# A change to a kernel

A Trainium2 kernel in raw Bass. Each change is traced through the code before it is run; then its result is given, and at the end why.

## The inputs

From the reference program:

~~~python
D_MODEL = 1024
BATCH = 1
SEQ = 512
DEPTH = 2
DEC_BATCH = 8
DEC_SEQ = 1
PAST_LEN = 2048
PAGE_SIZE = 128
N_MIXERS = 2
N_GMLP = (DEPTH + 1) // 2
N_ATT = DEPTH // 2
CHUNK = 128
GMLP_WIDTH = 2 * D_MODEL
GMLP_GROUPS = 8
GMLP_GROUP_DIM = GMLP_WIDTH // GMLP_GROUPS
N_HEADS = 16
HEAD_DIM = D_MODEL // N_HEADS
N_KV_HEADS = 4
GROUP = N_HEADS // N_KV_HEADS
IDX_HEADS = 8
IDX_DIM = 64
TOPK_MAX = 256
Q_BLOCK = 128
ROPE_THETA = 10000.0
IDX_SCALE = (IDX_DIM ** -0.5) * (IDX_HEADS ** -0.5)
ATT_SIZES = (N_HEADS * HEAD_DIM, N_KV_HEADS * HEAD_DIM, N_KV_HEADS * HEAD_DIM,
             IDX_HEADS * IDX_DIM, IDX_DIM, IDX_HEADS)
ATT_PROJ = sum(ATT_SIZES)
PEER_HEADS = 8
N_KEYS = 128
N_EXPERTS = N_KEYS * N_KEYS
PEER_TOPK = 16
PEER_KEY_DIM = 256
PEER_HALF = PEER_KEY_DIM // 2
PEER_BLOCK = 128
EPS = 1e-6
kernel_name = "gmlp_dsa_peer_hybrid_step"
~~~

The reference program's inputs, by name, type and shape:

~~~text
x_prompt: float32 [1, 512, 1024]
x_sample: float32 [8, 1, 1024]
cache_k: float32 [1, 160, 128, 4, 64]
cache_v: float32 [1, 160, 128, 4, 64]
cache_idx_k: float32 [1, 160, 128, 64]
page_table: int32 [8, 16]
norm_mix_g: float32 [2, 1024]
norm_ffn_g: float32 [2, 1024]
gmlp_w_in: float32 [1, 1024, 4096]
gmlp_v_g: float32 [1, 2048]
gmlp_w_s: float32 [1, 8, 128, 128]
gmlp_b_s: float32 [1, 8, 128]
gmlp_w_out: float32 [1, 2048, 1024]
att_w_in: float32 [1, 1024, 2120]
att_q_norm_g: float32 [1, 64]
att_k_norm_g: float32 [1, 64]
att_idx_k_norm_g: float32 [1, 64]
att_w_out: float32 [1, 1024, 1024]
peer_w_q: float32 [2, 1024, 2048]
peer_sub_k1: float32 [2, 128, 128]
peer_sub_k2: float32 [2, 128, 128]
peer_u: float32 [2, 16384, 1024]
peer_v: float32 [2, 16384, 1024]
~~~

## The kernel

This version passes the check below. Parts that the changes do not touch are left out, as marked.

~~~python
import math
from contextlib import ExitStack
import numpy as np
import concourse.bass as bass
from concourse import mybir
F32 = mybir.dt.float32
F32R = mybir.dt.float32r
BF16 = mybir.dt.bfloat16
U32 = mybir.dt.uint32
I32 = mybir.dt.int32
ALU = mybir.AluOpType
ACT = mybir.ActivationFunctionType
AX = mybir.AxisListType.X
P = 128
D = 1024
KC = D // P
TP, TS = 512, 8
T = TP + TS
HT = T // 2
NB = 5
BLOCK = [(b * P, P) for b in range(4)] + [(TP, TS)]
# ... lines 22 to 25 left out
NHEAD, NKV, HD, IH = 16, 4, 64, 8
PH, NK, TOPK = 8, 128, 16
# ... lines 28 to 36 stand in the diff
          ("att", 20), ("ao", 8), ("q1", HTN), ("s1", NK), ("y1", NK)]
BASE = {}
N_SLABS = 0
for _name, _n in PHASES:
    BASE[_name] = N_SLABS
    N_SLABS += _n
LEN = dict(PHASES)
DVE_TILES = {}
_t = 0
for _name, _n in PHASES:
    DVE_TILES[_name] = _t
# ... lines 48 to 52 left out
        self.at = 0
    def up(self, by=1):
        self.at = self.at + by
        return by
# ... lines 57 to 73 left out
def build(nc, a, outs, layers=2):
    LAST_L = layers - 1
    stop_slab = N_SLABS if layers == 2 else BASE["att"]
    es = ExitStack()
    with es:
        def sem(name):
            return es.enter_context(nc.semaphore(name))
        START = 16512
        def at(name, shape, dt, offset):
            assert offset + int(np.prod(shape[1:])) * mybir.dt.size(dt) <= 212800, (name, offset)
            return nc.alloc_sbuf_tensor_at(name, shape, dt, offset=START + offset)
        place = [0]
        def sb(name, shape, dt=F32):
            t = at(name, shape, dt, place[0])
            place[0] += (int(np.prod(shape[1:])) * mybir.dt.size(dt) + 31) // 32 * 32
            return t
        x = sb("x", [P, KC, T])
        h_at = place[0]
        h_hi = sb("h_hi", [P, KC, T], F32R)
        h_lo = sb("h_lo", [P, KC, T], F32R)
# ... lines 94 to 96 left out
        w_lo = [sb(f"w_lo{r}", [P, KC, P], F32R) for r in range(2)]
        ident = sb("ident", [P, P])
        ones = sb("ones", [P, P])
        gains = sb("gains", [P, 4, KC])
# ... lines 101 to 106 stand in the diff
        rms = sb("rms", [P, T])
        rstd = sb("rstd", [P, T])
        top = place[0]
        def region(start=None):
            p = [top if start is None else start]
            def take(name, shape, dt=F32):
                t = at(name, shape, dt, p[0])
                p[0] += (int(np.prod(shape[1:])) * mybir.dt.size(dt) + 31) // 32 * 32
                take.end = p[0]
                return t
            take.end = p[0]
            return take
        take = region()
# ... lines 120 to 138 left out
        take = region()
# ... lines 140 to 150 left out
        topv = take("topv", [P, PH, TOPK])
        topd = take("topd", [P, PH, TOPK])
        topp = take("topp", [P, PH, TOPK], U32)
        row = take("row", [P, 2, PH, TOPK], U32)
# ... lines 155 to 162 stand in the diff
        topvS = take("topvS", [P, 1, TOPK])
        topdS = take("topdS", [P, 1, TOPK])
        toppS = take("toppS", [P, 1, TOPK], U32)
        rowS = take("rowS", [P, 2, 1, TOPK], U32)
# ... lines 167 to 169 left out
        expert = take("expert", [P, TOPK], U32)
# ... lines 171 to 186 stand in the diff
        workS = at("workS", [P, 2, P], F32, rms_at + 1024)
        cworkS = at("cworkS", [P, 1, TOPK * TOPK], F32, rms_at + 1024)
# ... lines 189 to 201 stand in the diff
        qi_at = take.end
# ... lines 203 to 234 left out
        take = region(max(after_tiles, again_take.end))
# ... lines 236 to 269 left out
        tied = at("tied", [P, SK], F32, h_at)
# ... lines 271 to 278 stand in the diff
        loaded, x_loaded = sem("loaded"), sem("x_loaded")
# ... lines 280 to 289 left out
        dve_step, act_step = sem("dve_step"), sem("act_step")
        gate_exp_in, gate_exp_done = sem("gate_exp_in"), sem("gate_exp_done")
        route_done, routeT_done = sem("route_done"), sem("routeT_done")
        slotT_done, hot_done, gate_mm = sem("slotT_done"), sem("hot_done"), sem("gate_mm")
        gate_taken = sem("gate_taken")
        gate_stored = [sem(f"gate_stored{r}") for r in range(2)]
        act_stored = [sem(f"act_stored{r}") for r in range(2)]
        group_loaded = [sem(f"group_loaded{r}") for r in range(2)]
        y_mult, y_hi_done, y_lo_done = sem("y_mult"), sem("y_hi_done"), sem("y_lo_done")
        qS_done, s_sc_done, s_sc_taken = sem("qS_done"), sem("s_sc_done"), sem("s_sc_taken")
        h_rows_done, h_rows_taken = sem("h_rows_done"), sem("h_rows_taken")
        s_gate_in, s_gate_done, expert_done = sem("s_gate_in"), sem("s_gate_done"), sem("expert_done")
# ... lines 302 to 307 stand in the diff
        rms_h_done, rope_done = sem("rms_h_done"), sem("rope_done")
# ... lines 309 to 327 left out
                "k": lambda j: kT2[:, j, :], "v": lambda j: vA[:, j, :], "q": lambda j: qA[:, j, :]}
# ... lines 329 to 335 stand in the diff
            def load(n, r):
                sp.dma_start(raw[r][:], a["slabs"][n].rearrange("p (c m) -> p c m", c=KC)).then_inc(
                    raw_loaded[r], 16)
            sp.dma_start(x[:], a["xT"]).then_inc(x_loaded, 16)
            for r in range(4):
                load(r, r)
            def next_load(q, r):
                sp.wait_ge(hi_done, q * 4 + (r - 3))
                sp.wait_ge(lo_done, q * 4 + (r - 3))
# ... lines 345 to 349 left out
            def peer_loads(l, last):
                q0 = BASE[f"s{l}"] // 4
                H0 = l * 2 * NG
                done = [0]
                def step(q, r):
                    next_load(q + (q0 + 1), r)
                    n = q * 4 + r
                    sp.wait_ge(acc_free_act, n + (l * NK + 3))
                    sp.dma_start(act_d[l][n], gelu[:, r % 2, :]).then_inc(act_stored[r % 2], 16)
                def steps(count):
                    with sp.Fori(done[0] // 4, (done[0] + count) // 4, 1) as q:
                        for r in range(4):
                            step(q, r)
                    done[0] += count
                def store_gates(chunk, cpar, taken):
# ... lines 365 to 379 stand in the diff
                return sp.value_load(table[0:1, bass.ds(b * PAGES + u * UNIT + j, 1)], min_val=0, max_val=NPOOL - 1)
            loads(4, BASE["s0"] + 4)
            peer_loads(0, min(stop_slab, BASE["ao"] + 4))
            if layers == 2:
                sp.wait_ge(att_loaded, 16 * N_ATT)
                with sp.Fori(0, NU, 1) as u:
                    for b in range(0, TS, 2):
                        sp.wait_ge(unit_used, u * TS + (b + 1))
                        for j in range(UNIT):
                            sp.dma_start(unit[b % 4][:, j, :], a["ck"][bass.ds(page(b, u, j), 1)].squeeze(0)).then_inc(
# ... lines 390 to 399 left out
        def _(pe):
            def slab(n, r, par, m_hi, m_lo, start=True, stop=True, free=None, made=None):
# ... lines 402 to 414 left out
                last.then_inc(slab_done, 1)
            def dense(n, r, par, m_hi, m_lo, free, made=None):
                pe.wait_ge(hi_done, n + 1)
                pe.wait_ge(lo_done, n + 1)
# ... lines 419 to 425 stand in the diff
            def norm(k):
# ... lines 427 to 490 left out
            def linear(phase, k=None):
                def steps(i, made=None):
                    for r in range(4):
                        slab(i + (BASE[phase] + r), r % 2, r % 2, hh, hl,
                             free=(acc_free_dve, i + (DVE_TILES[phase] + r + 1)), made=made if r == 0 else None)
# ... lines 496 to 499 left out
            def peer(l):
                base = BASE[f"s{l}"]
                done = [0]
                def s_slab(i, k):
                    dense(i + (base + k), k % 2, k % 2, hh, hl, free=(acc_free_act, i + (ACT_TILES[f"s{l}"] + k + 1)))
                def s_only(count):
                    with pe.Fori(done[0], done[0] + count, 2) as i:
                        s_slab(i, 0)
                        s_slab(i, 1)
                    done[0] += count
                def gates(half, par):
                    pe.wait_ge(hot_done, half + 1)
# ... lines 512 to 518 left out
                H0 = l * 2 * NG
                pe.wait_ge(acc_free_dve, DVE_TILES[f"q{l}"] + HTN + 2)
# ... lines 521 to 531 stand in the diff
                    if b == 3:
# ... lines 533 to 539 stand in the diff
                        pe.wait_ge(gate_taken, 2 * (H0 + b * P // HG) + 2)
                        pe.wait_ge(slotT_done, B)
                    for j in range(4):
                        for k in range(4):
                            ht = 4 * j + k
                            last = pe.matmul(misc[0:w, j, k * P:(k + 1) * P], qT[:, ht, t0:t0 + w],
                                             subk[:, 2 * l + ht % 2, :], start=True, stop=True)
                        last.then_inc(score_done, 1)
                    if b == 0:
                        pe.wait_ge(s_sc_taken, l + 1)
# ... lines 550 to 564 stand in the diff
                def y_group(j, par):
                    for c in range(GRP):
                        m_hi = lambda k: y_hi[par][:, k, :]
                        m_lo = lambda k: y_lo[par][:, k, :]
                        if c == 0:
# ... lines 570 to 578 stand in the diff
                n_rot = [0]
                D0 = DVE_TILES["att"]
# ... lines 581 to 620 left out
                for k in range(STEPS):
# ... lines 622 to 630 left out
                    for half in range(2):
                        rows = slice(half * HD, (half + 1) * HD)
# ... lines 633 to 757 left out
        def _(act):
# ... lines 759 to 767 left out
            def ahead(q, r, last=False):
                if not last:
                    split(q + 1 if r == 3 else q, (r + 1) % 4)
            def norm(k, x_ready):
# ... lines 772 to 777 left out
                for c in range(KC):
                    act.wait_ge(hf_done, k * KC + c + 1)
                    act.activation(h_hi[:, c, :], sq[:, c, :], ACT.Copy).then_inc(h_hi_done, 1)
            act.dma_start(ones[:], a["ones"]).then_inc(x_loaded, 16)
            act.dma_start(gains[:], a["gains"]).then_inc(x_loaded, 16)
            act.dma_start(ident[:], a["ident"]).then_inc(loaded, 16)
            act.dma_start(iota[:], a["iota"]).then_inc(loaded, 16)
            act.dma_start(vgain[:], a["vgain"].partition_broadcast(P)).then_inc(loaded, 16)
            act.dma_start(mbias[:].rearrange("p g t -> p (g t)"), a["mbias"].partition_broadcast(P)).then_inc(loaded, 16)
            act.dma_start(wsT[:], a["wsT"]).then_inc(loaded, 16)
            act.dma_start(wdiag[:], a["wdiag"]).then_inc(loaded, 16)
            act.dma_start(subk[:, 0:2, :], a["subk"][:, 0:2, :]).then_inc(subk_loaded, 16)
            act.dma_start(subk[:, 2:4, :], a["subk"][:, 2:4, :]).then_inc(subk_loaded, 16)
# ... lines 791 to 796 stand in the diff
            def v_steps(q, first):
                for r in range(4):
                    ahead(q, r)
# ... lines 800 to 836 left out
            def plain(phase, last=False):
                q0 = BASE[phase] // 4
                with act.Fori(q0, q0 + LEN[phase] // 4, 1) as q:
                    for r in range(4):
                        ahead(q, r)
# ... lines 842 to 844 left out
            def peer(l):
                q0 = BASE[f"s{l}"] // 4
                B0 = BASE[f"s{l}"]
                done = [0]
                H0 = l * 2 * NG
                def s_step(q, r):
                    ahead(q + q0, r)
                    n = q * 4 + r
# ... lines 853 to 859 stand in the diff
                            s_step(q, r)
                    done[0] += count
                def take_gates(half, cpar, hpar, w=HG):
                    for q in range(2):
                        act.wait_ge(gate_mm, half * 2 + q + 1)
                        t0 = hpar * HG + q * 4
                        act.activation(gout[cpar][:, :, t0:t0 + 4].rearrange("p i t -> p t i"),
                                       misc[:, q, :].rearrange("p (t i) -> p t i", t=4),
                                       ACT.Copy).then_inc(gate_taken, 1)
                J = NK // GRP
                W0 = l * NK
                def load_group(j, par):
                    act.dma_start(abuf[par][:], act_d[l][bass.ds(j * GRP, GRP)].rearrange("i p t -> p i t")).then_inc(
                        group_loaded[par], 16)
                    act.dma_start(gbuf[par][:], gate_d[l][:, :, bass.ds(j * GRP, GRP), :].rearrange(
# ... lines 875 to 888 stand in the diff
                    for j in range(4):
                        act.wait_ge(score_done, 4 * B + j + 1)
                        act.activation(sc[0:w, 4 * j:4 * j + 4, :].rearrange("p k i -> p (k i)"),
# ... lines 892 to 898 stand in the diff
                        act.activation(dot_act[0:SR], dot[0:SR], ACT.Gelu_apprx_tanh).then_inc(dot_act_done, 1)
                    s_only(8)
                    if b == 1:
                        act.wait_ge(s_gate_in, l + 1)
                        act.activation(routeS[0:SR, 2], topdS[0:SR], ACT.Exp).then_inc(s_gate_done, 1)
                    act.wait_ge(gate_exp_in, B + 1)
# ... lines 905 to 917 stand in the diff
                            if r % 2 == 0:
# ... lines 919 to 958 stand in the diff
# ... lines 959 to 1088 left out
        def _(dve):
# ... lines 1090 to 1224 left out
            def routing(l, b):
                t0, w = BLOCK[b]
# ... lines 1227 to 1240 left out
            def sample_dot(l, k):
# ... lines 1242 to 1246 left out
                dve.tensor_tensor_reduce(out=v_sum[0:SR], in0=rows[k % 2][0:SR], in1=h_rows[0:SR], scale=1.0, scalar=0.0,
                                         op0=ALU.mult, op1=ALU.add, accum_out=dot[0:SR, k:k + 1]).then_inc(rows_used, 1)
            def sample_value(l, k):
# ... lines 1250 to 1252 left out
                if k == 0:
                    dve.tensor_scalar(v_sum[0:SR], rows[0][0:SR], weight, None, ALU.mult).then_inc(rows_used, 1)
                else:
# ... lines 1256 to 1261 stand in the diff
                for t in range(HG):
                    dve.tensor_scalar(hot1[par][:, t, :], iota[:], idxT[:, 0, t0 + t:t0 + t + 1], None, ALU.is_equal)
                    last = dve.tensor_scalar(hot_gate[par][:, t, :], iota[:], idxT[:, 1, t0 + t:t0 + t + 1],
                                             gateT[:, t0 + t:t0 + t + 1], ALU.is_equal, ALU.mult)
                last.then_inc(hot_done, 1)
            def peer(l):
# ... lines 1268 to 1272 left out
                H0 = l * 2 * NG
# ... lines 1274 to 1280 left out
                for b, (t0, w) in enumerate(BLOCK[:NDB]):
# ... lines 1282 to 1285 left out
                    if b == 1:
                        dve.wait_ge(s_gate_done, l + 1)
                        shares(SR, 1, routeS, gsumS).then_inc(dve_step, step.up())
                    if b == 2:
                        dve.wait_ge(dot_act_done, l + 1)
                        dve.tensor_tensor(dot_act[0:SR], dot_act[0:SR], routeS[0:SR, 2, 0], ALU.mult).then_inc(
# ... lines 1292 to 1338 stand in the diff
                dve.wait_ge(att_loaded, 16 * N_ATT)
# ... lines 1340 to 1558 left out
        def _(pool):
# ... lines 1560 to 1565 left out
            def ahead(q, r, last=False):
                if not last:
                    split(q + 1 if r == 3 else q, (r + 1) % 4)
            def plain(q0, count):
                with pool.Fori(q0, q0 + count, 1) as q:
                    for r in range(4):
                        ahead(q, r)
# ... lines 1573 to 1584 left out
            def peer(l):
                q0 = BASE[f"s{l}"] // 4
                done = 0
                def fetch(of, l, k, j):
                    if j >= 2:
                        pool.wait_ge(rows_used, j - 1)
                    pool.indirect_dma_start(out=rows[k % 2][0:SR, :], out_offset=None, in_=a[f"{of}{l}"],
                                            in_offset=bass.IndirectOffsetOnAxis(ap=expert[0:SR, k:k + 1], axis=0)).then_inc(
# ... lines 1593 to 1600 stand in the diff
                    plain(q0 + done // 4, 2)
# ... lines 1602 to 1607 left out
                    done += 4
                    for r in range(P // HG):
                        ahead(q0 + (done + r) // 4, r % 4)
# ... lines 1611 to 1640 stand in the diff
                for dst, src in ((cosT, "cos"), (sinT, "sin"), (rot, "rot"), (headones, "headones"), (again, "again"),
# ... lines 1642 to 1648 left out
                def scale(s):
# ... lines 1650 to 1701 left out
def layout(i, layers=2):
# ... lines 1703 to 1718 left out
    arrays = {
# ... lines 1720 to 1729 left out
        "wcaus": (s <= t).astype(f),
# ... lines 1731 to 1736 stand in the diff
        arrays[f"v{l}"] = np.asarray(i["peer_v"])[l]
# ... lines 1738 to 1782 left out
~~~

## The check

Each version is built for the chip and then run in the instruction-level simulator with its race detector on. The run must end, and the outputs must be finite and agree with the reference within bounds. A version can fail by a data race, a semaphore race, a deadlock, NaN or inf, wrong values, a read of memory that it has not written, or a refusal by the build. The simulator fills memory that was never written with NaN and refuses most reads of bytes that still belong to an earlier tile. The race detector takes semaphore waits and drains, with what follows from them, as order. Queue order serves between TensorE's matmuls and transposes, except in the row-tile case below; on another engine it does not order a compute instruction's write after an earlier compute instruction's read, whatever the distance. It also counts as data races, when nothing orders them, two engines on one PSUM bank and 32-partition quadrant, reads included; two matmuls from different row tiles of one tiling mode into one bank and quadrant; and two Pool instructions in which different Q7 cores both read or both write the same 16 partitions, the cores being counted from each operand's start partition. A wait on an engine's compute instruction covers its earlier compute instructions. Most reads of SBUF or PSUM bytes last written under another tensor's name are refused, padding included.

## Change 1, to the kernel above

~~~diff
--- before.py
+++ after.py
@@ -28,9 +28,12 @@
 HTN = 2 * PH
 SLOTS = PH * TOPK
 TG = 16
-NG = TP // TG
+ND = 448
+NSG = (TP - ND) // TG
+NG = ND // TG
 NDB = TP // P
 SR = PH * TS
+RB = 4
 GRP = 8
 LOW = -3.0e38
 PHASES = [("v_in", VT), ("u_in", VT), ("w_out", VT), ("q0", HTN), ("s0", NK), ("y0", NK),
@@ -101,6 +104,7 @@
         iota = sb("iota", [P, P])
         subk = sb("subk", [P, 4, P])
         sel_t = sb("sel_t", [SR, TS])
+        sel_p = sb("sel_p", [P, TG])
         ms_at = place[0]
         ms = sb("ms", [P, T])
         rms_at = place[0]
@@ -155,8 +159,6 @@
         rowf = take("rowf", [P, 2, PH, TOPK])
         route = take("route", [P, 3, PH, TOPK])
         gsum = take("gsum", [P, 2, PH])
-        idxT = take("idxT", [P, 2, TP])
-        gateT = take("gateT", [P, TP])
         keyvS = take("keyvS", [P, 2, TOPK])
         keyiS = take("keyiS", [P, 2, TOPK], U32)
         keyfS = take("keyfS", [P, 2, TOPK])
@@ -171,16 +173,27 @@
         dot = take("dot", [P, TOPK])
         dot_act = take("dot_act", [P, TOPK])
         qS = take("qS", [P, 2, SR])
+        idxT = take("idxT", [P, 2, ND])
+        gateT = take("gateT", [P, ND])
         y_tail = take.end
-        gelu = take("gelu", [P, 2, TP])
+        gelu = take("gelu", [P, 2, ND])
+        gates_at = take.end
         HG = TG // 2
         hot1 = [take(f"hot1_{r}", [P, HG, P]) for r in range(2)]
         hot_gate = [take(f"hot_gate{r}", [P, HG, P]) for r in range(2)]
         gout = [take(f"gout{r}", [P, P, TG]) for r in range(2)]
-        rows_at = take.end
+        gates_end = take.end
         rows = [take(f"rows{r}", [P, D]) for r in range(2)]
         h_rows = take("h_rows", [P, D])
         v_sum = take("v_sum", [P, D])
+        h_sp = at("h_sp", [P, KC, NSG * TG], F32, take.end - 2 * 4 * D)
+        v_out = v_sum
+        routeP = take("routeP", [P, NSG, 3, TOPK])
+        expertP = take("expertP", [P, NSG, TOPK], U32)
+        dotP = take("dotP", [P, TOPK])
+        dot_actP = take("dot_actP", [P, TOPK])
+        weightP = take("weightP", [P, TOPK])
+        hSP = at("hSP", [P, KC, P], F32, ms_at)
         hS = at("hS", [P, KC, SR], F32, ms_at)
         scS = at("scS", [P, 2, P], F32, rms_at)
         candS = at("candS", [P, 1, TOPK, TOPK], F32, rms_at)
@@ -189,13 +202,16 @@
         hotS = at("hotS", [P, 1, TOPK, TOPK], F32, rms_at + 1024)
         take = region()
         abuf, gbuf = [None] * 2, [None] * 2
-        abuf[0], gbuf[0] = take("abuf0", [P, GRP, TP]), take("gbuf0", [P, NG, GRP, TG])
+        abuf[0], gbuf[0] = take("abuf0", [P, GRP, ND]), take("gbuf0", [P, NG, GRP, TG])
         assert take.end <= sc_at
-        y_hi = [take("y_hi0", [P, GRP, TP], F32R), h_hi]
-        y_lo = [take("y_lo0", [P, GRP, TP], F32R), h_lo]
+        y_hi = [take("y_hi0", [P, GRP, ND], F32R), h_hi]
+        y_lo = [take("y_lo0", [P, GRP, ND], F32R), h_lo]
+        rows_p = rows + [take("rows_p2", [P, D])]
         assert take.end <= y_tail
-        abuf[1], gbuf[1] = take("abuf1", [P, GRP, TP]), take("gbuf1", [P, NG, GRP, TG])
-        assert take.end <= rows_at
+        take = region(gates_at)
+        abuf[1], gbuf[1] = take("abuf1", [P, GRP, ND]), take("gbuf1", [P, NG, GRP, TG])
+        rows_p.append(take("rows_p3", [P, D]))
+        assert take.end <= gates_end
         take = region()
         kiT = take("kiT", [P, T])
         wiT = take("wiT", [P, T])
@@ -271,8 +287,9 @@
         assert h_take.end <= h_at + 2 * 4 * KC * T
         acc = es.enter_context(nc.psum_tensor("acc", [P, 2, 2, 512], F32))
         misc = es.enter_context(nc.psum_tensor("misc", [P, 4, 512], F32))
-        act_d = [nc.dram_tensor(f"act_d{l}", [NK, P, TP], F32).ap() for l in range(2)]
+        act_d = [nc.dram_tensor(f"act_d{l}", [NK, P, ND], F32).ap() for l in range(2)]
         gate_d = [nc.dram_tensor(f"gate_d{l}", [NG, P, NK, TG], F32).ap() for l in range(2)]
+        route_d = [nc.dram_tensor(f"route_d{l}", [NSG, TG, 3, PH, TOPK], F32).ap() for l in range(2)]
         raw_loaded = [sem(f"raw_loaded{r}") for r in range(4)]
         hi_done, lo_done, slab_done = sem("hi_done"), sem("lo_done"), sem("slab_done")
         acc_free_dve, acc_free_act = sem("acc_free_dve"), sem("acc_free_act")
@@ -302,6 +319,11 @@
         rows_loaded = [sem(f"rows_loaded{r}") for r in range(2)]
         rows_used, dots_done, dot_act_done = sem("rows_used"), sem("dots_done"), sem("dot_act_done")
         v_sum_done, s_y_done, s_y_added = sem("v_sum_done"), sem("s_y_done"), sem("s_y_added")
+        p_route_stored, p_route_loaded, p_expert_done = sem("p_route_stored"), sem("p_route_loaded"), sem("p_expert_done")
+        p_hS_done, p_h_rows_done = sem("p_hS_done"), sem("p_h_rows_done")
+        p_rows_loaded = [sem(f"p_rows_loaded{r}") for r in range(RB)]
+        p_rows_used, p_act_done = sem("p_rows_used"), sem("p_act_done")
+        p_v_out_done, p_y_done, p_y_added = sem("p_v_out_done"), sem("p_y_done"), sem("p_y_added")
         stored = sem("stored")
         att_loaded, sqh_done, traw_done = sem("att_loaded"), sem("sqh_done"), sem("traw_done")
         hs_done, hs_taken, rot_done = sem("hs_done"), sem("hs_taken"), sem("rot_done")
@@ -329,7 +351,10 @@
         oS_tok_done, oS_turned = sem("oS_tok_done"), sem("oS_turned")
         ra_done, ra_used, rrms_done, rrms_used = sem("ra_done"), sem("ra_used"), sem("rrms_done"), sem("rrms_used")
         block = es.enter_context(nc.Block())
-        N_CONST = 9
+        TAIL = 2 * TOPK - 8
+        Y_FIRST = 2 * TOPK - TAIL
+        STEPS_OF = [min(P, ND - b * P) // HG for b in range(NDB)]
+        N_CONST = 10
         N_ATT = 13
         @block.sync
         def _(sp):
@@ -365,15 +390,27 @@
                     sp.wait_ge(gate_taken, taken)
                     sp.dma_start(gate_d[l][chunk], gout[cpar][:]).then_inc(gate_stored[cpar], 16)
                 for b in range(4):
-                    steps(12)
+                    if b < 3:
+                        steps(12)
+                    else:
+                        steps(8)
+                        sp.wait_ge(route_done, l * NDB + 4)
+                        sp.dma_start(route_d[l].rearrange("g t k h s -> (g t) k h s"),
+                                     route[P - NSG * TG:P]).then_inc(p_route_stored, 16)
+                        steps(4)
+                        sp.wait_ge(p_route_stored, 16 * (l + 1))
+                        for g in range(NSG):
+                            for h in range(PH):
+                                sp.dma_start(routeP[h * TG:(h + 1) * TG, g], route_d[l][g, :, :, h]).then_inc(
+                                    p_route_loaded, 16)
                     q1 = done[0] // 4
-                    with sp.Fori(q1, q1 + P // HG // 4, 1) as q:
+                    with sp.Fori(q1, q1 + STEPS_OF[b] // 4, 1) as q:
                         for r in range(4):
                             step(q, r)
                             if r % 2:
                                 half = q * 4 + (b * P // HG - 4 * q1 + r + H0)
                                 store_gates(q * 2 + (b * P // TG - 2 * q1 + r // 2), r // 2, half * 2 + 4)
-                    done[0] += P // HG
+                    done[0] += STEPS_OF[b]
                 steps(NK - done[0])
                 loads(BASE[f"s{l}"] + NK + 4, last)
             def page(b, u, j):
@@ -419,7 +456,7 @@
                 pe.wait_ge(*free)
                 for c in range(KC):
                     for w, m in ((w_hi[r], m_hi), (w_hi[r], m_lo), (w_lo[r], m_hi)):
-                        last = pe.matmul(acc[:, par, 0, :], w[:, c, :], m(c)[:, 0:TP],
+                        last = pe.matmul(acc[:, 0, par, 0:ND], w[:, c, :], m(c)[:, 0:ND],
                                          start=c == 0 and w is w_hi[r] and m is m_hi,
                                          stop=c == KC - 1 and w is w_lo[r])
                 last.then_inc(slab_done, 1)
@@ -521,11 +558,11 @@
                 pe.wait_ge(subk_loaded, 16 * (l + 1))
                 pe.wait_ge(qS_done, l + 1)
                 for j in range(2):
-                    last = pe.matmul(acc[0:SR, 1, 0, j * P:(j + 1) * P], qS[:, j, :], subk[:, 2 * l + j, :],
+                    last = pe.matmul(acc[0:SR, 0, 1, j * P:(j + 1) * P], qS[:, j, :], subk[:, 2 * l + j, :],
                                      start=True, stop=True)
                 last.then_inc(s_sc_done, 1)
                 for c in range(KC):
-                    last = pe.transpose(acc[0:SR, c // 4, 1, (c % 4) * P:(c % 4 + 1) * P], hS[:, c, :], ident[:])
+                    last = pe.transpose(acc[0:SR, 1, c // 4, (c % 4) * P:(c % 4 + 1) * P], hS[:, c, :], ident[:])
                 last.then_inc(h_rows_done, 1)
                 for b, (t0, w) in enumerate(BLOCK[:NDB]):
                     B = l * NDB + b
@@ -533,7 +570,7 @@
                         pe.wait_ge(v_sum_done, l + 1)
                         pe.wait_ge(h_rows_taken, l + 1)
                         for c in range(KC):
-                            last = pe.matmul(acc[:, 0, 1, c * TS:(c + 1) * TS], v_sum[0:SR, c * P:(c + 1) * P],
+                            last = pe.matmul(acc[:, 1, 0, c * TS:(c + 1) * TS], v_sum[0:SR, c * P:(c + 1) * P],
                                              sel_t[:], start=True, stop=True)
                         last.then_inc(s_y_done, 1)
                     if b:
@@ -550,15 +587,33 @@
                     s_only(12)
                     pe.wait_ge(route_done, B + 1)
                     pe.wait_ge(score_taken, 4 * (B + 1))
+                    wd = min(w, ND - t0)
                     for k in range(3):
-                        last = pe.transpose(misc[:, 2, k * P:k * P + w],
-                                            route[0:w, k].rearrange("p h k -> p (h k)"), ident[0:w, 0:w])
+                        last = pe.transpose(misc[:, 2, k * P:k * P + wd],
+                                            route[0:wd, k].rearrange("p h k -> p (h k)"), ident[0:wd, 0:wd])
                     last.then_inc(routeT_done, 1)
-                    with pe.Fori(0, P // HG, 4) as i:
+                    with pe.Fori(0, STEPS_OF[b], 4) as i:
                         for r in range(4):
                             s_slab(i, done[0] + r)
                             gates(i + (H0 + b * P // HG + r), r % 2)
-                    done[0] += P // HG
+                    done[0] += STEPS_OF[b]
+                def group_h(g):
+                    pe.wait_ge(p_hS_done, l * NSG + g + 1)
+                    if g == 0:
+                        pe.wait_ge(s_y_added, l + 1)
+                    else:
+                        pe.wait_ge(p_rows_used, (l * NSG + g - 1) * 2 * TOPK + TOPK)
+                    for c in range(KC):
+                        last = pe.transpose(acc[:, 1, c // 4, (c % 4) * P:(c % 4 + 1) * P], hSP[:, c, :], ident[:])
+                    last.then_inc(p_h_rows_done, 1)
+                def group_y(g):
+                    pe.wait_ge(p_v_out_done, l * NSG + g + 1)
+                    for c in range(KC):
+                        last = pe.matmul(misc[:, 2, c * TG:(c + 1) * TG], v_out[:, c * P:(c + 1) * P], sel_p[:],
+                                         start=True, stop=True)
+                    last.then_inc(p_y_done, 1)
+                s_only(2)
+                group_h(0)
                 s_only(NK - done[0])
                 base = BASE[f"y{l}"]
                 W0 = l * NK
@@ -570,9 +625,14 @@
                             pe.wait_ge(y_lo_done, j * GRP + (W0 + GRP))
                         dense(j * GRP + (base + c), c % 2, c % 2, m_hi, m_lo,
                               free=(acc_free_dve, j * GRP + (DVE_TILES[f"y{l}"] + c + 1)))
-                with pe.Fori(0, NK // GRP, 2) as j:
-                    y_group(j, 0)
-                    y_group(j + 1, 1)
+                for g in range(NSG):
+                    if g + 1 < NSG:
+                        group_h(g + 1)
+                    y_group(4 * g, 0)
+                    y_group(4 * g + 1, 1)
+                    group_y(g)
+                    y_group(4 * g + 2, 0)
+                    y_group(4 * g + 3, 1)
             def attention():
                 base = BASE["att"]
                 norm_at = [0]
@@ -791,6 +851,7 @@
             act.dma_start(wcaus[:], a["wcaus"]).then_inc(loaded, 16)
             act.dma_start(weye[:], a["weye"]).then_inc(loaded, 16)
             act.dma_start(sel_t[:], a["sel_t"]).then_inc(loaded, 16)
+            act.dma_start(sel_p[:], a["sel_p"]).then_inc(loaded, 16)
             split(0, 0, first=True)
             act.wait_ge(x_loaded, 48)
             norm(0, None)
@@ -853,7 +914,7 @@
                     par = r % 2
                     act.wait_ge(slab_done, n + (B0 + 1))
                     act.wait_ge(act_stored[par], (q * 2 + (l * NK // 2 + r // 2 + 1)) * 16)
-                    act.activation(gelu[:, par, :], acc[:, par, 0, :], ACT.Gelu_apprx_tanh).then_inc(acc_free_act, 1)
+                    act.activation(gelu[:, par, :], acc[:, 0, par, 0:ND], ACT.Gelu_apprx_tanh).then_inc(acc_free_act, 1)
                 def s_only(count):
                     with act.Fori(done[0] // 4, (done[0] + count) // 4, 1) as q:
                         for r in range(4):
@@ -875,14 +936,15 @@
                         "n p i t -> p n i t")).then_inc(group_loaded[par], 16)
                 def load_first():
                     for par in range(2):
-                        act.wait_ge(act_stored[par], (l * NK // 2 + GRP // 2 + 1) * 16)
+                        act.wait_ge(act_stored[par], (l * NK // 2 + 2 * GRP // 2 + 1) * 16)
                         act.wait_ge(gate_stored[par], ((l + 1) * NG // 2 + 1) * 16)
                     load_group(0, 0)
+                    load_group(1, 1)
                 def hi_part(j, c, par):
                     act.wait_ge(y_mult, j * GRP + (W0 + c + 1))
-                    act.activation(y_hi[par][:, c, 0:TP], abuf[par][:, c, :], ACT.Copy).then_inc(y_hi_done, 1)
+                    act.activation(y_hi[par][:, c, 0:ND], abuf[par][:, c, :], ACT.Copy).then_inc(y_hi_done, 1)
                 act.wait_ge(s_sc_done, l + 1)
-                act.activation(scS[0:SR], acc[0:SR, 1, 0, 0:2 * P].rearrange("p (s i) -> p s i", s=2),
+                act.activation(scS[0:SR], acc[0:SR, 0, 1, 0:2 * P].rearrange("p (s i) -> p s i", s=2),
                                ACT.Copy).then_inc(s_sc_taken, 1)
                 for b, (t0, w) in enumerate(BLOCK[:NDB]):
                     B = l * NDB + b
@@ -892,7 +954,7 @@
                                        misc[0:w, j, :], ACT.Copy).then_inc(score_taken, 1)
                     if b == 0:
                         act.wait_ge(h_rows_done, l + 1)
-                        act.activation(h_rows[0:SR].rearrange("p (k d) -> p k d", k=2), acc[0:SR, :, 1, :],
+                        act.activation(h_rows[0:SR].rearrange("p (k d) -> p k d", k=2), acc[0:SR, 1],
                                        ACT.Copy).then_inc(h_rows_taken, 1)
                     if b == 2:
                         act.wait_ge(dots_done, l + 1)
@@ -905,13 +967,15 @@
                     act.activation(route[0:w, 2], topd[0:w], ACT.Exp).then_inc(gate_exp_done, 1)
                     s_only(4)
                     act.wait_ge(routeT_done, B + 1)
-                    act.activation(idxT[:, :, t0:t0 + w], misc[:, 2, 0:2 * P].rearrange("p (k t) -> p k t", k=2)[:, :, 0:w],
+                    wd = min(w, ND - t0)
+                    act.activation(idxT[:, :, t0:t0 + wd],
+                                   misc[:, 2, 0:2 * P].rearrange("p (k t) -> p k t", k=2)[:, :, 0:wd],
                                    ACT.Copy).then_inc(act_step, step.up())
                     act.wait_ge(act_step, step.at)
-                    act.activation(gateT[:, t0:t0 + w], misc[:, 2, 2 * P:2 * P + w], ACT.Copy).then_inc(slotT_done, 1)
+                    act.activation(gateT[:, t0:t0 + wd], misc[:, 2, 2 * P:2 * P + wd], ACT.Copy).then_inc(slotT_done, 1)
                     C0 = b * P // TG
                     q1 = done[0] // 4
-                    with act.Fori(q1, q1 + P // HG // 4, 1) as q:
+                    with act.Fori(q1, q1 + STEPS_OF[b] // 4, 1) as q:
                         for r in range(4):
                             s_step(q, r)
                             cpar = r // 2
@@ -919,40 +983,43 @@
                                 act.wait_ge(gate_stored[cpar], (q + (C0 // 2 - q1 + 1 + l * NG // 2)) * 16)
                             half = q * 4 + (C0 * 2 - 4 * q1 + r + H0)
                             take_gates(half, cpar, r % 2)
-                    done[0] += P // HG
+                    done[0] += STEPS_OF[b]
+                def group_act(g):
+                    act.wait_ge(p_rows_used, (l * NSG + g) * 2 * TOPK + TOPK)
+                    act.activation(dot_actP[:], dotP[:], ACT.Gelu_apprx_tanh).then_inc(p_act_done, 1)
+                def group_out(g):
+                    act.wait_ge(p_rows_used, (l * NSG + g + 1) * 2 * TOPK)
+                    if g:
+                        act.wait_ge(p_y_done, l * NSG + g)
+                    act.activation(v_out[:].rearrange("p (k d) -> p k d", k=2), misc[:, 0:2, :], ACT.Copy).then_inc(
+                        p_v_out_done, 1)
                 s_only(8)
                 load_first()
-                s_only(4)
-                assert NK - done[0] == 4
+                s_only(8)
+                group_act(0)
+                s_only(NK - 4 - done[0])
                 q = done[0] // 4
                 for r in range(4):
                     s_step(q, r)
-                    if r >= 2:
-                        for c in range(GRP // 2):
-                            hi_part(0, (r - 2) * GRP // 2 + c, 0)
-                for par in range(2):
-                    act.wait_ge(act_stored[par], ((l + 1) * (NK // 2) + 1) * 16)
-                for par in range(2):
-                    act.wait_ge(gate_stored[par], ((l + 1) * NG // 2 + 1) * 16)
-                act.wait_ge(hot_done, H0 + 2 * NG)
-                load_group(1, 1)
+                    for c in range(2 * r, 2 * r + 2):
+                        hi_part(0, c, 0)
                 yq0 = BASE[f"y{l}"] // 4
-                def y_group(jh, par, last):
-                    j = jh * 2 + par
-                    if last < 2:
-                        act.wait_ge(y_lo_done, j * GRP + (W0 + GRP))
-                        load_group(j + 2, par)
+                for j in range(J):
+                    par = j % 2
+                    if 0 < j < J - 1:
+                        act.wait_ge(y_lo_done, W0 + j * GRP)
+                        load_group(j + 1, 1 - par)
                     for c in range(GRP):
-                        ahead(j * 2 + (yq0 + c // 4), c % 4, last=(l == LAST_L and last == 3 and c == GRP - 1))
-                        if last < 3:
+                        n = j * GRP + c
+                        ahead(yq0 + n // 4, n % 4, last=l == LAST_L and n == NK - 1)
+                        if j + 1 < J:
                             if c == 0:
                                 act.wait_ge(slab_done, j * GRP + BASE[f"y{l}"])
                             hi_part(j + 1, c, 1 - par)
-                with act.Fori(0, J // 2 - 1, 1) as jh:
-                    y_group(jh, 0, 0)
-                    y_group(jh, 1, 0)
-                y_group(J // 2 - 1, 0, 2)
-                y_group(J // 2 - 1, 1, 3)
+                        if n % 32 == Y_FIRST % 32 + TOPK and n // 32 < NSG - 1:
+                            group_act(n // 32 + 1)
+                        if n % 32 == Y_FIRST % 32 + 1 and n // 32 < NSG:
+                            group_out(n // 32)
             def attention():
                 base = BASE["att"]
                 q0 = base // 4
@@ -1256,6 +1323,44 @@
                     dve.wait_ge(rows_used, j)
                     dve.scalar_tensor_tensor(v_sum[0:SR], rows[k % 2][0:SR], weight, v_sum[0:SR], ALU.mult,
                                              ALU.add).then_inc(rows_used, 1)
+            def group_rows(l, g):
+                if g:
+                    dve.wait_ge(p_h_rows_done, l * NSG + g)
+                dve.tensor_copy(hSP[:].rearrange("p c (h t) -> p c h t", h=PH),
+                                h_sp[:, :, g * TG:(g + 1) * TG].unsqueeze(2).to_broadcast([P, KC, PH, TG])).then_inc(
+                    p_hS_done, 1)
+            def group_dot(l, g, k):
+                i = l * NSG * 2 * TOPK + g * 2 * TOPK + k
+                if k == 0:
+                    dve.wait_ge(p_h_rows_done, l * NSG + g + 1)
+                dve.wait_ge(p_rows_loaded[i % RB], 16 * (i // RB + 1))
+                row = rows_p[i % RB]
+                dve.tensor_tensor_reduce(out=row[:].rearrange("p (k d) -> p k d", k=2), in0=acc[:, 1],
+                                         in1=row[:].rearrange("p (k d) -> p k d", k=2), scale=1.0, scalar=0.0,
+                                         op0=ALU.mult, op1=ALU.add, accum_out=dotP[:, k:k + 1]).then_inc(p_rows_used, 1)
+            def group_value(l, g, k):
+                i = l * NSG * 2 * TOPK + g * 2 * TOPK + TOPK + k
+                total = misc[:, 0:2, :]
+                if k == 0:
+                    dve.wait_ge(p_act_done, l * NSG + g + 1)
+                    dve.tensor_tensor(weightP[:], dot_actP[:], routeP[:, g, 2], ALU.mult).then_inc(dve_step, step.up())
+                    dve.wait_ge(dve_step, step.at)
+                    if g:
+                        dve.wait_ge(p_v_out_done, l * NSG + g)
+                dve.wait_ge(p_rows_loaded[i % RB], 16 * (i // RB + 1))
+                row = rows_p[i % RB][:].rearrange("p (k d) -> p k d", k=2)
+                if k == 0:
+                    dve.tensor_scalar(total, row, weightP[:, 0:1], None, ALU.mult).then_inc(p_rows_used, 1)
+                else:
+                    dve.wait_ge(p_rows_used, i)
+                    dve.scalar_tensor_tensor(total, row, weightP[:, k:k + 1], total, ALU.mult, ALU.add).then_inc(
+                        p_rows_used, 1)
+            def group_add(l, g):
+                dve.wait_ge(p_y_done, l * NSG + g + 1)
+                t0 = ND + g * TG
+                dve.tensor_tensor(x[:, :, t0:t0 + TG], x[:, :, t0:t0 + TG],
+                                  misc[:, 2, 0:KC * TG].rearrange("p (c t) -> p c t", c=KC), ALU.add).then_inc(
+                    p_y_added, 1)
             def one_hots(half, t0, par, first):
                 if not first:
                     dve.wait_ge(gate_mm, half * 2 - 2)
@@ -1292,47 +1397,79 @@
                             dve_step, step.up())
                         dve.wait_ge(dve_step, step.at)
                     dve.wait_ge(slotT_done, B + 1)
-                    for r in range(w // HG):
+                    if b == 3:
+                        dve.wait_ge(s_y_done, l + 1)
+                        dve.tensor_tensor(x[:, :, TP:T], x[:, :, TP:T],
+                                          acc[:, 1, 0, 0:KC * TS].rearrange("p (c t) -> p c t", c=KC),
+                                          ALU.add).then_inc(s_y_added, 1)
+                        dve.tensor_tensor(h_sp[:], h_hi[:, :, ND:TP].bitcast(F32), h_lo[:, :, ND:TP].bitcast(F32),
+                                          ALU.add).then_inc(dve_step, step.up())
+                        dve.wait_ge(dve_step, step.at)
+                        group_rows(l, 0)
+                    for r in range(STEPS_OF[b]):
                         half = H0 + t0 // HG + r
                         one_hots(half, t0 + r * HG, r % 2, half < 2)
                         if b == 1:
                             sample_dot(l, r)
                         if b == 2:
                             sample_value(l, r)
+                        if b == 3 and r == 3:
+                            dve.wait_ge(p_route_loaded, 16 * NSG * PH * (l + 1))
+                            dve.scalar_tensor_tensor(expertP[:], routeP[:, :, 0], float(NK), routeP[:, :, 1], ALU.mult,
+                                                     ALU.add).then_inc(p_expert_done, 1)
                     if b == 1:
                         dve.wait_ge(rows_used, l * 2 * TOPK + TOPK)
                         dve.sem_inc(dots_done, 1)
                     if b == 2:
                         dve.wait_ge(rows_used, (l + 1) * 2 * TOPK)
                         dve.sem_inc(v_sum_done, 1)
-                dve.wait_ge(s_y_done, l + 1)
-                dve.tensor_tensor(x[:, :, TP:T], x[:, :, TP:T],
-                                  acc[:, 0, 1, 0:KC * TS].rearrange("p (c t) -> p c t", c=KC), ALU.add).then_inc(s_y_added, 1)
                 W0 = l * NK
                 J = NK // GRP
                 GL0 = l * (J // 2)
-                def weigh(j, jh, c, par):
+                def weigh(j, c):
+                    par = j % 2
                     if c == 0:
-                        dve.wait_ge(group_loaded[par], jh * 32 + 32 * (GL0 + 1))
+                        dve.wait_ge(group_loaded[par], 32 * (GL0 + j // 2 + 1))
                     dve.tensor_tensor(abuf[par][:, c, :].rearrange("p (n t) -> p n t", t=TG),
                                       abuf[par][:, c, :].rearrange("p (n t) -> p n t", t=TG),
                                       gbuf[par][:, :, c, :], ALU.mult).then_inc(y_mult, 1)
+                def low_part(j, c):
+                    par = j % 2
+                    dve.wait_ge(y_hi_done, W0 + j * GRP + c + 1)
+                    dve.tensor_tensor(y_lo[par][:, c, 0:ND], abuf[par][:, c, :], y_hi[par][:, c, 0:ND].bitcast(F32),
+                                      ALU.subtract).then_inc(y_lo_done, 1)
+                def sparse(i):
+                    g, k = divmod(i, 2 * TOPK)
+                    if k < TOPK:
+                        group_dot(l, g, k)
+                    else:
+                        group_value(l, g, k - TOPK)
+                    if k == TOPK and g + 1 < NSG:
+                        group_rows(l, g + 1)
+                for i in range(TOPK):
+                    sparse(i)
                 for c in range(GRP):
-                    weigh(0, 0, c, 0)
-                def y_group(jh, par, last):
-                    for c in range(GRP):
-                        j = jh * 2 + par
-                        if not last:
-                            weigh(j + 1, jh + par, c, 1 - par)
-                        dve.wait_ge(slab_done, j * GRP + (BASE[f"y{l}"] + c + 1))
-                        dve.wait_ge(acc_free_dve, j * GRP + (DVE_TILES[f"y{l}"] + c + 2 - GRP + 1))
-                        dve.tensor_tensor(x[:, c, 0:TP], x[:, c, 0:TP], acc[:, c % 2, 0, :],
-                                          ALU.add).then_inc(acc_free_dve, 1)
-                with dve.Fori(0, J // 2 - 1, 1) as jh:
-                    y_group(jh, 0, False)
-                    y_group(jh, 1, False)
-                y_group(J // 2 - 1, 0, False)
-                y_group(J // 2 - 1, 1, True)
+                    weigh(0, c)
+                for c in range(GRP):
+                    sparse(TOPK + c)
+                    low_part(0, c)
+                for n in range(NK):
+                    j, c = divmod(n, GRP)
+                    if j + 1 < J:
+                        if c == 0:
+                            weigh(j + 1, 0)
+                        if c + 1 < GRP:
+                            weigh(j + 1, c + 1)
+                    if TAIL + n < NSG * 2 * TOPK:
+                        sparse(TAIL + n)
+                    if j + 1 < J:
+                        low_part(j + 1, c)
+                    if n % 32 == 18 and n // 32 < NSG:
+                        group_add(l, n // 32)
+                    dve.wait_ge(slab_done, BASE[f"y{l}"] + n + 1)
+                    dve.wait_ge(acc_free_dve, DVE_TILES[f"y{l}"] + n + 2 - GRP + 1)
+                    dve.tensor_tensor(x[:, c, 0:ND], x[:, c, 0:ND], acc[:, 0, c % 2, 0:ND],
+                                      ALU.add).then_inc(acc_free_dve, 1)
             def attention():
                 base = BASE["att"]
                 n_norm, n_rot = [0], [0]
@@ -1593,8 +1730,8 @@
                         rows_loaded[k % 2], 16)
                 for b in range(NDB):
                     if b not in (1, 2):
-                        plain(q0 + done // 4, 3 + P // HG // 4)
-                        done += 12 + P // HG
+                        plain(q0 + done // 4, 3 + STEPS_OF[b] // 4)
+                        done += 12 + STEPS_OF[b]
                         continue
                     j0 = l * 2 * TOPK + (TOPK if b == 2 else 0)
                     of = "u" if b == 1 else "v"
@@ -1611,30 +1748,26 @@
                         if r < TOPK - 2:
                             fetch(of, l, r + 2, j0 + r + 2)
                     done += P // HG
-                plain(q0 + done // 4, (NK - 4 - done) // 4)
-                done = NK - 4
-                W0 = l * NK
-                J = NK // GRP
-                def low_part(j, c, par):
-                    pool.wait_ge(y_hi_done, j * GRP + (W0 + c + 1))
-                    pool.tensor_tensor(y_lo[par][:, c, 0:TP], abuf[par][:, c, :], y_hi[par][:, c, 0:TP].bitcast(F32),
-                                       ALU.subtract).then_inc(y_lo_done, 1)
-                for r in range(4):
-                    ahead(q0 + done // 4, r)
-                    if r >= 2:
-                        for c in range(GRP // 2):
-                            low_part(0, (r - 2) * GRP // 2 + c, 0)
-                yq0 = BASE[f"y{l}"] // 4
-                def y_group(j, par, last):
-                    for c in range(GRP):
-                        ahead(j * 2 + (yq0 + c // 4), c % 4, last=l == LAST_L and last and c == GRP - 1)
-                        if not last:
-                            low_part(j + 1, c, 1 - par)
-                with pool.Fori(0, J - 2, 2) as j:
-                    y_group(j, 0, False)
-                    y_group(j + 1, 1, False)
-                y_group(J - 2, 0, False)
-                y_group(J - 1, 1, True)
+                def group_fetch(i):
+                    g, k = divmod(i, 2 * TOPK)
+                    n = l * NSG * 2 * TOPK + i
+                    if n >= RB:
+                        pool.wait_ge(p_rows_used, n - RB + 1)
+                    of = "u" if k < TOPK else "v"
+                    pool.indirect_dma_start(out=rows_p[n % RB][:], out_offset=None, in_=a[f"{of}{l}"],
+                                            in_offset=bass.IndirectOffsetOnAxis(
+                                                ap=expertP[:, g, k % TOPK:k % TOPK + 1], axis=0)).then_inc(
+                        p_rows_loaded[n % RB], 16)
+                fetched = 0
+                for n in range(done, 2 * NK):
+                    ahead(q0 + n // 4, n % 4, last=l == LAST_L and n == 2 * NK - 1)
+                    if n == done:
+                        pool.wait_ge(p_expert_done, l + 1)
+                        for par in range(2):
+                            pool.wait_ge(gate_stored[par], ((l + 1) * NG // 2 + 1) * 16)
+                    while fetched < min(n - done + 3, NSG * 2 * TOPK):
+                        group_fetch(fetched)
+                        fetched += 1
             peer(0)
             if layers == 2:
                 pool.wait_ge(acc_free_dve, DVE_TILES["att"] + 2)
@@ -1731,6 +1864,7 @@
         "weye": np.eye(TS, dtype=f),
         "subk": keys,
         "sel_t": np.tile(np.eye(TS, dtype=f), (PH, 1)),
+        "sel_p": np.tile(np.eye(TG, dtype=f), (PH, 1)),
     }
     for l in range(layers):
         arrays[f"u{l}"] = np.asarray(i["peer_u"])[l]
~~~

### Trace

1. Hunks in order.
   - Constants: ND=448, NSG=4, NG=28, RB=4.
   - SBUF: `sel_p`, shorter `idxT`/`gateT`/`gelu`, and `h_sp`, `v_out`, `routeP`, `expertP`, `dotP`, `dot_actP`, `weightP`, `hSP`, `rows_p`. `abuf[1]`/`gbuf[1]` move to `gates_at`.
   - DRAM: `act_d` and `gate_d` shrink, `route_d` is new.
   - Semaphores: the `p_*` set. `STEPS_OF`=[16,16,16,8], TAIL=24, Y_FIRST=8, N_CONST=10.
   - SP: a route round trip in block 3.
   - PE: dense tiles move from `acc[:, par, 0]` to `acc[:, 0, par]`; `group_h` and `group_y` are new.
   - ACT: new load order; final `act_stored`, `gate_stored` and `hot_done` waits dropped before `load_group(1, 1)`; `group_act`, `group_out` added.
   - DVE: sparse rows, `low_part` moved here, unrolled y loop. Pool: `group_fetch`.

2. Space. `abuf1`+`gbuf1` take 8·448·4 + 28·8·16·4 = 28672 bytes and `rows_p3` 4096, so 32768. From `gates_at`, hot1, hot_gate and gout hold 8192+8192+16384 = 32768, so the assert holds with equality. The lower region needs 61440; the old one needed 65536 below `y_tail`, which falls by only 768. The high end of the peer region changes by -512-512-256+64+768+256+192 = 0 bytes.

3. Aliases. `h_sp` starts 8192 below the end of `v_sum`, so its 2048 bytes lie in `h_rows`, last read by block 1 dots; `dve.wait_ge(rows_used, ...)` closes that. `hSP` covers 4096 bytes from `ms_at`, over `hS` and sample scratch. DVE holds `s_y_done` (PE, after the `hS` transposes) and a full `dve_step` wait before `group_rows(l, 0)`. `v_out` reuses `v_sum` after `s_y_done`, and ACT gets there through `p_rows_used`.

4. Does the SP route trip block? SP waits `route_done` ≥ 4l+4 after steps 84..91, with loads issued through 95. ACT's `s_only(8)` needs only splits through 92, and the exp behind `route_done` needs nothing later from SP. SP then runs steps 92..95 and waits `p_route_stored`. Thirty-two loads give 512 per layer, equal to `16 * NSG * PH * (l + 1)`. Partition h·16+t receives `route_d[g, t, :, h]`, which matches `sel_p`.

5. PSUM banks. Score rows in `acc[.., 0, 1]` are taken before slab 1 (`s_sc_taken`). `acc[:, 1]` goes ACT (`h_rows_taken`) → PE s_y → DVE (`s_y_added`) → `group_h(0)`. Later `group_h(g)` waits `p_rows_used` at (4l+g-1)·32+16, when the previous group's dots have finished. Dense now stays in `acc[:, 0]`, so the DVE dot reads share no bank with it. Could the next linear phase overwrite y slab 127? The slab body is left out; its input is a norm of the finished x, so the question does not support a finding.

6. Sparse counts. `group_fetch` waits `p_rows_used` ≥ n-3, so row n-4 has been used; each of four slots has its own semaphore. `group_value` at k>0 waits `p_rows_used` ≥ i, closing the read-after-write on `misc[:, 0:2]`. Each vector instruction has at most one PSUM tensor input, as the Trainium skill's PSUM page requires.
   - First: `sparse(0..15)` precedes `group_act(0)`, reached by ACT after slab 119.
   - Middle: dot 47 is at n=23, `group_act(1)` at n=24, value 48 at n=24 after weigh(4,1), so ACT's hi_part(4,0) is fed first.
   - Last: value 127 at n=103, `group_out(3)` at 105, `group_y(3)` before slab 112, `group_add` at 114. No cycle appears.

7. Pool fetches three rows at n=104 after `p_expert_done` and all 14 gate stores per parity. Those stores follow the gate matmuls and one-hots, so `rows_p2` and `rows_p3` do not land on live `idxT`, `gateT`, hot1 or gout. The removed `hot_done` wait is covered the same way: `gate_stored` in `load_first` is the full count.

8. Now the removed `act_stored` wait. The old code had `act.wait_ge(act_stored[par], ((l + 1) * (NK // 2) + 1) * 16)`: 65·16 in layer 0, one unit being an initial credit and 64 the stores of that parity. The new `load_first` waits (l·64 + 8 + 1)·16 = 144, which proves slabs 0..15 stored: exactly groups 0 and 1, loaded there. What proves the later groups?

9. `s_step` waits `(q * 2 + (l * NK // 2 + r // 2 + 1)) * 16`. At n=126 (q=31, r=2) this is (62+1+1)·16 = 64·16: the credit plus 63 even stores, 0..124. At n=127 it is also 64·16, odd stores through 125. So ACT has proof for slabs 0..125, and groups 2..14 (slabs 16..119) are safe.

10. Group 15 holds slabs 120..127. At j=14 ACT executes `act.wait_ge(y_lo_done, W0 + j * GRP)` then `load_group(15, 1)`, whose source is `act_d[l][bass.ds(120, 8)]`. Stores 126 and 127 were issued by SP with `.then_inc(act_stored[r % 2], 16)`; their completion takes the counts to 65·16. Does anything on the way to j=14 wait for that? `y_lo_done` comes from DVE, which waits `y_hi_done`, `group_loaded`, slab and `p_*` semaphores; `slab_done` is PE's; hi and lo splits wait raw loads. No printed line after n=127 in this layer waits `act_stored`.

11. Could SP's later raw loads, which engines do wait for, imply the earlier stores? The Trainium skill's DMA page says completion is not FIFO per issuing engine, and that a DMA reading what an earlier DMA wrote must wait on its semaphore. SP's issue after `acc_free_act` orders only the store's start. A read of `act_d` slabs 126 and 127 is therefore unordered with their writes. In time, over a hundred y slabs separate them, so the data is probably right; the order is missing nonetheless.

12. The remaining y handling closes: `abuf[0]` is reloaded at j=1 after `y_lo_done` ≥ W0+8 (group 0 consumed), and `y_hi[1 - par]` is rewritten after `slab_done` through group j-1.

13. Weighing. The one defect is the DRAM read by group 15 of stores 126 and 127, present in every schedule since the wait is simply gone. It should be reported as a data race. Values, build and progress look sound; the doubt is whether the detector credits something on SP's queue as order.

Verdict before the run: it fails with a data race (chance of passing: 24 in 100).

### Result

The version passed the check. It also gave the right result on a Trainium2 chip.

## Why change 1 passed

A near version deadlocked:

~~~text
DeadlockException: Deadlock detected!
simulate(): machine quiescent with 6 timeline(s) still parked — deadlock:
  Core 0: PL waits for DVE, DVE waits for ACT, ACT waits for PE, PE waits for PL.
  The program has branches, so an instruction said to be still to come may never run.
  Core 0: PL is stuck at I-32273 (RegisterMove, just before kernel.py:1757): p_rows_used (Sem179) is 16 and must be >= 17. DVE I-26263 (TensorScalarPtr, kernel.py:1353) would add 1, but comes 2 instructions after I-26260, where DVE is stuck; 239 more instructions would add to it.
[cut]
~~~

From that version to this one:

~~~diff
--- before.py
+++ after.py
@@ -996,10 +996,10 @@
                 s_only(8)
                 load_first()
+                s_only(8)
+                group_act(0)
                 s_only(NK - 4 - done[0])
                 q = done[0] // 4
                 for r in range(4):
                     s_step(q, r)
-                    if r == 0:
-                        group_act(0)
                     for c in range(2 * r, 2 * r + 2):
                         hi_part(0, c, 0)
~~~

The point that decides between the two versions is `group_act(0)` against Pool, which issues both weight splits and row fetches in order. Pool starts the tail at slab 104; trip n issues `ahead`, which splits slab n+1, then fetches up to index n-104+2.

Fetch 20 comes at n=122, after split 123 and before split 124. It needs `p_rows_used` ≥ 17, which only the first `group_value` supplies, after `dve.wait_ge(p_act_done, ...)`.

In the near version, ACT called `group_act(0)` only after `s_step` of slab 124. That step waits for PE's slab 124, which needs Pool's split 124, queued behind fetch 20. The message shows this ring: Pool on DVE, DVE on ACT, ACT on PE, PE on Pool, with `p_rows_used` at 16 and 17 needed. DVE's own wait is likely `p_act_done`.

Here ACT's `done[0]` is 104. Two `s_only(8)` calls take it through slab 119, then `group_act(0)` runs. Split 119 is issued at n=118, where fetches reach 16 and need only `p_rows_used` ≥ 13. The 16 dots therefore finish and ACT releases DVE.

The deciding rule comes from the code and message: the activation must precede any ACT step whose slab needs a split queued behind fetch 20.

The trace in hindsight. The forecast was wrong. Step 11 went wrong with "completion is not FIFO per issuing engine". That warning concerns a later DMA on fewer engines. The DMA page also says a semaphore increment lands only after every earlier write from its SDMA engine. The store and the raw loads both have a slowest dimension of 128, so likely 16 engines each. SP issues `loads(BASE[f"s{l}"] + NK + 4, last)` after stores 126 and 127, and later slabs depend on those loads, so with 16 engines each a full `raw_loaded` would cover the stores. Whether the detector used this is not shown; the split's own wait is left out. Steps 8 to 10 count correctly but stop at `act_stored`, and step 13 inherits the error.

Step 6 found `group_act(0)` after slab 119 but wrote "No cycle appears", which is true of this version, without running Pool's `while fetched < min(n - done + 3, ...)` against `ahead`.

To carry over. When an in-order queue mixes producing for a pipeline with throttled fetches, find the first fetch that needs another engine's step, and check that this step does not need anything queued behind the fetch. Before calling a dropped DMA wait a race, check whether a later waited DMA issued by the same engine, as SP's raw loads are here, uses all the same SDMA engines.
